# A change to a kernel

A Trainium2 kernel in raw Bass. Each change is traced through the code before it is run; then its result is given, and at the end why.

## The inputs

From the reference program:

~~~python
D_MODEL = 2048
BATCH = 1
SEQ = 256
DEPTH = 1
D_RNN = 2048
RNN_BLOCKS = 16
RNN_BLOCK_W = D_RNN // RNN_BLOCKS
CONV_W = 4
LRU_C = 8.0
HEAD_DIM = 128
HEADS_PER_GROUP = 8
DILATED_GROUPS = ((128, 1), (512, 4), (2048, 16))
N_GROUPS = len(DILATED_GROUPS)
N_ATTN_HEADS = N_GROUPS * HEADS_PER_GROUP
D_QKV = N_ATTN_HEADS * HEAD_DIM
D_ATTN_OUT = HEADS_PER_GROUP * HEAD_DIM
ATTN_BLOCK = 128
ROPE_THETA = 500000.0
ROT_DIM = HEAD_DIM // 4
NORM_EPS = 1e-6
SPLIT_SIZES = (D_RNN, D_RNN, D_QKV, D_QKV, D_QKV, D_ATTN_OUT, D_MODEL, D_MODEL)
D_IN_TOTAL = 2 * D_RNN + 3 * D_QKV + D_ATTN_OUT + 2 * D_MODEL
DEPTH_2 = 2
CHUNK = 64
Q_BLOCK = 128
EPS = 1e-6
N_BRANCH = 3
BRANCH_WIDTH = D_MODEL // 2
A_NOPE = 128
A_ROPE = 64
A_V = 128
A_HEADS = BRANCH_WIDTH // A_V
A_Q_RANK = D_MODEL // 4
A_KV_RANK = D_MODEL // 8
A_ROPE_THETA = 10000.0
B_DK = 64
B_DV = 128
B_HEADS = BRANCH_WIDTH // B_DV
B_ROT = B_DK // 4
B_ROPE_THETA = 500000.0
C_DH = 128
C_LEFT_CHUNKS = 8
def setup_inputs(seed=0):
    out = dict(first_inputs(seed))
    for name, value in second_inputs(seed + 1).items():
        if name != "x":
            out[name + "_2"] = value
    return out
def setup_inputs(seed=0):
    import zlib
    import numpy as np
    out = dict(_drawn_inputs(seed))
    spreads = {}
    factors = {'b_rg': 8.0,
     'b_ig': 8.0,
     'ln_post_g': 3.62,
     'g_pre_2': 6.128,
     'a_g_cq_2': 8.0,
     'a_g_ckv_2': 8.0,
     'a_g_q_2': 8.0,
     'a_g_k_2': 8.0,
     'b_g_q_2': 8.0,
     'b_g_k_2': 8.0,
     'b_lam_2': 3.01,
     'b_g_sub_2': 8.0,
     'c_g_q_2': 8.0,
     'c_g_k_2': 8.0,
     'c_rel_bias_2': 6.784}
    for name, (base, spread) in spreads.items():
        noise = np.random.default_rng([zlib.crc32(name.encode()), seed]).standard_normal(out[name].shape)
        drawn = base * np.exp(spread * noise) if base else spread * noise
        out[name] = jnp.asarray(drawn.astype(out[name].dtype))
    for name, factor in factors.items():
        out[name] = (out[name] * factor).astype(out[name].dtype)
    return out
~~~

## The kernel

This version passes the check below. Parts that the changes do not touch are left out, as marked.

~~~python
from contextlib import ExitStack
import numpy as np
import concourse.bass as bass
from concourse import mybir
F32 = mybir.dt.float32
F32R = mybir.dt.float32r
ALU = mybir.AluOpType
ACT = mybir.ActivationFunctionType
AX = mybir.AxisListType
P = 128
S = 256
D = 2048
NT = D // P
UC = 2048
CH = 256
NCH = D // CH
PAIRS = 4
SM = S + P
EPS = 1e-6
LRU_C = 8.0
RNN_X, RNN_G, QKV, D_QKV = 0, 2048, 4096, 3072
Q1, K1, V1 = QKV, QKV + D_QKV, QKV + 2 * D_QKV
Z1 = QKV + 3 * D_QKV
G_RNN, G_ATT = Z1 + 1024, Z1 + 1024 + D
D_IN1 = G_ATT + D
A_CQ, A_CKV, A_KR, A_Z = 0, 512, 768, 832
B_Q = A_Z + 1024
B_K, B_V, B_Z = B_Q + 1024, B_Q + 2048, B_Q + 3072
C_Q = B_Q + 4096
C_K, C_V, C_Z = C_Q + 1024, C_Q + 2048, C_Q + 3072
GATE = C_Q + 4096
D_IN2 = GATE + 3 * D
V_PRE, V_CW, V_CB, V_BR, V_BI, V_LAM, V_POST, N_V1 = 0, 16, 80, 96, 112, 128, 144, 160
W_PRE, W_CQ, W_CKV, W_AQN, W_AQR, W_AKN, W_AKR = 0, 16, 20, 22, 23, 24, 25
W_BQ, W_BK, W_BS, W_QC, W_KC, W_LI, W_1LI, N_V2 = 26, 27, 28, 29, 30, 31, 32, 33
T_C, T_S, T_R, T_M, N_TAB = 0, 256, 512, 640, 640 + 1152
def events(text):
    out = []
    for word in text.split():
        what = word.rstrip("0123456789-")
        first, _, last = word[len(what):].partition("-")
        out += [(what, j) for j in range(int(first or 0), int(last or first or 0) + 1)]
    return out
EVENTS = {
# ... lines 45 to 49 left out
ACT_EVENTS = EVENTS | {
# ... lines 51 to 53 left out
DVE_EVENTS = {
# ... lines 55 to 59 left out
MAPS = {"1": 3, "A": 1, "B": 2, "C": 1}
SCALE = {"1": 128 ** -0.5, "A": 192 ** -0.5, "B": 64 ** -0.5, "C": 128 ** -0.5}
def units(kind):
    return sum(e[0] == "u" for e in EVENTS[kind])
def chunk_of_unit(kind):
    if kind == "A":
        return {0: [0, 1], 1: [2, 3], 3: [4], 5: [5]}
    return {j: [j // 2] for j in range(1, units(kind), 2)}
CHUNKS = {"1": 12, "A": 6, "B": 6, "C": 6}
U_RX, U_RG, U_GR, U_YR, U_P1 = 0, 16, 32, 48, 64
C_RX, C_RG, C_GR, C_YR, C_P1 = 0, 8, 16, 24, 32
U_YA = U_P1 + PAIRS * units("1")
C_YA = C_P1 + PAIRS * CHUNKS["1"]
U_WO, C_WO = U_YA + 8, C_YA + 8
U_L, C_L = U_WO + 16, C_WO + 8
LU_A0, LC_A0 = 0, 0
LU = {"A": 16}
LC = {"A": 8}
LU_BR, LC_BR = {}, {}
# ... lines 79 to 83 left out
LU_WO, LC_WO = LU_BR["C"] + 8, LC_BR["C"] + 8
LU_N, LC_N = LU_WO + 16, LC_WO + 8
PI = {"A": 0, "B": 1, "C": 2}
G_YR, G_YA, G_L, G_N = 0, NCH, 2 * NCH, 3 * NCH
class Steps:
    def __init__(self, eng, sem):
        self.eng, self.sem, self.base, self.n = eng, sem, 0, 0
    def done(self, ins):
        ins.then_inc(self.sem, 1)
        self.n += 1
        self.eng.wait_ge(self.sem, self.base + self.n)
    def loop(self, i, per):
        saved = (self.base, self.n)
        self.base, self.n = self.base + self.n + i * per, 0
        return saved, per
    def end(self, mark, times):
        (base, n), per = mark
        assert self.n == per, f"this body takes {self.n} steps, not {per}"
        self.base, self.n = base, n + per * times
def build(nc, xT, w_in, w_gate, w_rnn, w_att, w_o, w_in2, w_uq, w_ukv, w_br, w_out2,
          vec1, vec2, blam, consts, tabs, bias_c, outT):
    ctx = ExitStack()
    with ctx:
        def sb(name, cols, dt=F32):
            return ctx.enter_context(nc.sbuf_tensor(name, [P, cols], dt))
        def sem(name):
            return ctx.enter_context(nc.semaphore(name))
        raw = sb("raw", 2 * UC)
# ... lines 112 to 124 left out
        pg = ctx.enter_context(nc.psum_tensor("pg", [P, 4 * 512], F32))
        pa = ctx.enter_context(nc.psum_tensor("pa", [P, 4 * 512], F32))
        hl4 = hl[:, :].rearrange("p (s h n) -> p s h n", s=2, h=2)
# ... lines 128 to 152 left out
        eps = sm[:, 0:1]
        lam = sm[:, 1:2]
        lam2 = sm[:, 2:4]
        nmax_, lsum_, rsum_, lamr = sm[:, 4:8], sm[:, 8:12], sm[:, 12:16], sm[:, 16:20]
        zero = sm[:, 20:21]
        cl, ncl = sm[:, 24:40], sm[:, 40:56]
        sp_t = [sm[:, 56 + 16 * j:72 + 16 * j] for j in range(6)]
        raw_landed = [sem("raw_landed0"), sem("raw_landed1")]
        x_landed = [sem(f"x_landed{q}") for q in range(4)]
        vec_landed, tab_landed, rw_landed, lam_landed, out_stored = (
            sem(n) for n in ("vec_landed", "tab_landed", "rw_landed", "lam_landed", "out_stored"))
        hi_done, lo_done, unit_done = sem("hi_done"), sem("lo_done"), sem("unit_done")
        corr_copied, evac_done = sem("corr_copied"), sem("evac_done")
        act_steps, dve_steps, pool_steps = sem("act_steps"), sem("dve_steps"), sem("pool_steps")
        n_sq, n_sum, n_mean, n_rs, n_val, n_hi, h_even, h_odd = (
            sem(n) for n in ("n_sq", "n_sum", "n_mean", "n_rs", "n_val", "n_hi", "h_even", "h_odd"))
# ... lines 169 to 176 left out
        scores_done, max_ready, exp_done, probs_ready, tr_done, pt_ready, pv_done = (
            sem(n) for n in ("scores_done", "max_ready", "exp_done", "probs_ready", "tr_done", "pt_ready",
                             "pv_done"))
        o_ready, o_hi, u_ready = sem("o_ready"), sem("o_hi"), sem("u_ready")
        osq_ready, on_done, or_ready = sem("osq_ready"), sem("on_done"), sem("or_ready")
        a_sq, a_sum, a_rs, a_val, a_hi, a_ready, a_rot, kr_ready, a_zs, a_zdone = (
            sem(n) for n in ("a_sq", "a_sum", "a_rs", "a_val", "a_hi", "a_ready", "a_rot", "kr_ready", "a_zs",
                             "a_zdone"))
        kr_landed = [sem("kr_landed0"), sem("kr_landed1")]
        lam_prod, lam_exp = sem("lam_prod"), sem("lam_exp")
        merged, mix_hi, mix_ready = sem("merged"), sem("mix_hi"), sem("mix_ready")
        block = ctx.enter_context(nc.Block())
        def after(step, first, count, stride=2):
            return {first + stride * q: [(step, q)] for q in range(count)}
        def merge(*parts):
            return {c: [w for part in parts for w in part.get(c, [])] for c in range(2 * NCH)}
# ... lines 193 to 198 left out
        def rec(q):
            b = 8 * (q % 3)
            return w3[:, b:b + 4, :], w3[:, b + 4:b + 8, :], x3[:, 4 * (q % 2):4 * (q % 2) + 4, :], m3[:, quarters[q], :]
# ... lines 202 to 204 left out
        def pi_of(kind, l, p):
            return p if kind == "1" else 4 + 12 * l + 4 * PI[kind] + p
        def rot_of(kind, l, p):
            return 2 * p if kind == "1" else 8 + 8 * l + 4 * PI[kind] + p
        def n_of(l, p):
            return 8 * l + 2 * p
        def sums_of(j):
            return nt3[:, 4 + 2 * j:6 + 2 * j, :]
        def score_bank(kind, e):
            return e if kind in "AC" else 0
        def score_cols(kind, e):
            return (sc_1 if kind == "1" else sc_l)[:, SM * score_bank(kind, e):][:, 0:SM * MAPS[kind]]
        def transposed(kind, e):
            if kind == "1":
                return pa3[:, 0:3, 0:SM], pt_1.rearrange("p (m n) -> p m n", m=3)
            if kind == "B" or e == 0:
                return pa3[:, 2:3, 0:SM], pt_l.unsqueeze(1)
            return pa3[:, 0:1, 0:SM], nt3[:, 2:4, :].rearrange("p t n -> p (t n)")[:, 0:SM].unsqueeze(1)
        def weighted(kind, e):
            return pa3[:, 3 if e == 0 else 1 if kind in "AC" else 2, 0:S]
        def head_stats(kind, e):
            n = 2 * score_bank(kind, e)
            return nmax_[:, n:], lsum_[:, n:], rsum_[:, n:]
        def softmax_parts(kind, e):
            nm = MAPS[kind]
            sc = score_cols(kind, e)
            if kind == "1":
                maps = sc.rearrange("p (m n) -> p m n", m=nm)
                return [maps[:, :, 0:S], maps[:, :, S:SM]]
            return [sc[:, SM * m + a:SM * m + b] for m in range(nm) for a, b in ((0, S), (S, SM))]
        @block.sync
        def _(sp):
            x_in = xT.rearrange("(t p) n -> p t n", p=P)
            for q in range(4):
                sp.dma_start(x3[:, quarters[q], :], x_in[:, quarters[q], :]).then_inc(x_landed[q], 16)
            sp.dma_start(cst[:, :], consts).then_inc(vec_landed, 16)
            sp.dma_start(v1[:, :], vec1).then_inc(vec_landed, 16)
            def load(u, j, src, n=UC):
                sp.wait_ge(lo_done, u + 1)
                k = src.shape[0] // P
                sp.dma_start(raw[:, j % 2 * UC:j % 2 * UC + n].rearrange("p (k n) -> p k n", k=k),
                             src.rearrange("(k p) n -> p k n", p=P)).then_inc(raw_landed[j % 2], 16)
            def wide(u, j, w, col, k0=0):
                load(u, j, w[bass.ds(k0, 1024), bass.ds(col, CH)])
            def product(w, col, u0, first=0, end=NCH):
                with sp.Fori(first, end) as i:
                    for j in range(2):
                        wide(u0 + 2 * i + j, j, w, col + i * CH, 1024 * j)
            def half_product(w, u0):
                with sp.Fori(0, NCH // 2) as i:
                    for j in range(2):
                        wide(u0 + 2 * i + j, j, w, (2 * i + j) * CH)
            def rnn_weights(h):
                if h:
                    sp.wait_ge(rc_mm, 8)
                for j in range(2):
                    sp.dma_start(x3[:, 8 + 4 * j:12 + 4 * j, :].rearrange("p t n -> p (t n)"),
                                 w_gate[j, :, 1024 * h:1024 * h + 1024]).then_inc(rw_landed, 16)
# ... lines 263 to 285 left out
            with sp.Fori(0, 2) as l:
                ul = U_L + l * LU_N
                wl = w_in2[bass.ds(l * D, D), :]
                def wide2(u, j, col, k0):
                    load(u, j, w_in2[bass.ds(l * D + k0, 1024), bass.ds(col, CH)])
                sp.wait_ge(u_ready, 2 * (PAIRS + 12 * l))
                sp.dma_start(v2[:, :], vec2[bass.ds(l * P, P), :]).then_inc(vec_landed, 16)
                sp.dma_start(nt3[:, 9, :], blam[bass.ds(l * P, P), :]).then_inc(lam_landed, 16)
                cols = [A_CQ, A_CQ + CH, A_CKV, A_KR] + [A_Z + CH * j for j in range(4)]
                for c, col in enumerate(cols):
                    for j in range(2):
                        if c == 3:
                            sp.wait_ge(lo_done, ul + 2 * c + j + 1)
                            src = w_in2[bass.ds(l * D + 1024 * j, 1024), bass.ds(col, 64)]
                            dst = raw[:, j * UC:j * UC + UC].rearrange("p (k n) -> p k n", k=8)
                            for e, landed in enumerate((raw_landed[j], kr_landed[j])):
                                sp.dma_start(dst[:, :, 64 * e:64 * e + 64],
                                             src.rearrange("(k p) n -> p k n", p=P)).then_inc(landed, 16)
                            continue
                        wide2(ul + 2 * c + j, j, col, 1024 * j)
                    if c == 0:
                        sp.dma_start(tab[:, :], tabs[1]).then_inc(tab_landed, 16)
                with sp.Fori(0, PAIRS) as p:
                    u = ul + LU["A"] + p * units("A")
                    load(u, 0, w_uq[bass.ds(l * 512, 512), bass.ds(p * 384, 384)], 4 * 384)
                    load(u + 1, 1, w_ukv[bass.ds(l * 256, 256), bass.ds(p * 512, 512)], 2 * 512)
                    for j in range(4):
                        wide2(u + 2 + j, j, GATE + (2 * p + j // 2) * CH, 1024 * (j % 2))
                def branch(kind):
                    with sp.Fori(0, NCH // 2) as i:
                        for j in range(2):
                            load(ul + LU_BR[kind] + 2 * i + j, j,
                                 w_br[bass.ds((l * 3 + PI[kind]) * 1024, 1024), bass.ds((2 * i + j) * CH, CH)])
                branch("A")
                for kind, q0 in (("B", B_Q), ("C", C_Q)):
# ... lines 321 to 323 left out
                    with sp.Fori(0, PAIRS) as p:
                        u = ul + LU[kind] + p * units(kind)
                        for part in range(4):
                            for j in range(2):
                                wide2(u + 2 * part + j, j, q0 + 1024 * part + p * CH, 1024 * j)
                            if part == 2 and kind == "C":
                                sp.wait_ge(u_ready, 2 * (PAIRS + 12 * l + 8) + 2 * p)
                                sp.dma_start(tab[:, T_M:T_M + 768],
                                             bias_c[bass.ds((l * PAIRS + p) * P, P), :]).then_inc(tab_landed, 16)
                        for j in range(4):
                            wide2(u + 8 + j, j, GATE + PI[kind] * D + (2 * p + j // 2) * CH, 1024 * (j % 2))
                    branch(kind)
                with sp.Fori(0, NCH) as i:
                    for j in range(2):
                        load(ul + LU_WO + 2 * i + j, j, w_out2[bass.ds(l * D + 1024 * j, 1024), bass.ds(i * CH, CH)])
            for j in range(2):
                load(U_L + 2 * LU_N + j, j, w_out2[0:P, 0:CH], CH)
            x_out = outT.rearrange("(t p) n -> p t n", p=P)
            for q in range(4):
                sp.wait_ge(evac_done, C_L + 2 * LC_N + 2 - 2 * (3 - q))
                sp.dma_start(x_out[:, quarters[q], :], x3[:, quarters[q], :]).then_inc(out_stored, 16)
            sp.wait_ge(out_stored, 64)
            sp.wait_ge(raw_landed[1], 8 * (U_L + 2 * LU_N) + 16)
        @block.tensor
        def _(pe):
            def mm(out, lhsT, rhs, start, stop):
                return nc.tensor.matmul(out, lhsT, rhs, start=start, stop=stop, skip_group_check=True)
            def split_view(j, n):
                return [hl4[:, j % 2, h, :].rearrange("p (k n) -> p k n", n=n) if UC % n == 0 else
                        hl4[:, j % 2, h, 0:UC // n * n].rearrange("p (k n) -> p k n", n=n) for h in range(2)]
            def feature_major(bank, wh, wl, op, ks, start, stop, base=0):
                for n, k in enumerate(ks):
                    mm(pg3[:, bank, :], wh[:, k - base], op[:, k, :], start and n == 0, False)
                    ins = mm(pg3[:, bank, S:], wl[:, k - base], op[:, k, 0:S], False, stop and n == len(ks) - 1)
                return ins
            def token_major(bank, tok, hiw, low, both, op, ks, start, stop):
                for n, k in enumerate(ks):
                    mm(pg3[:, bank, :], op[:, k, tok * P:tok * P + P], both[:, n], start and n == 0, False)
                    ins = mm(pg3[:, bank, S:], op[:, k, S + tok * P:S + tok * P + P], hiw[:, n], False,
                             stop and n == len(ks) - 1)
                return ins
            def both_view(j, n):
                return hl4[:, j % 2, :, :].rearrange("p h (k n) -> p k h n", n=n)
            def by_parts(j, cj, op, base, parts, first, last):
                wh, wl = split_view(j, CH)
                for n, (wait, ks) in enumerate(parts):
                    wait()
                    for s in range(2):
                        cs = slice(s * P, s * P + P)
                        ins = feature_major(2 * (cj % 2) + s, wh[:, :, cs], wl[:, :, cs], op, ks, first and n == 0,
                                            last and n == len(parts) - 1, base)
                ins.then_inc(unit_done, 1)
            def unit(u, j, c, cj, op, first, last, form="f", subs=2, parts=None):
                pe.wait_ge(lo_done, u + 3)
                if first:
                    pe.wait_ge(evac_done, c + 1)
                base = 0 if first else 8
                ks = range(base, base + 8)
                if parts is not None:
                    by_parts(j, cj, op, base, parts, first, last)
                    return
                wh, wl = split_view(j, CH)
                for s in range(subs):
                    bank = 2 * (cj % 2) + s
                    if form == "f":
                        cs = slice(s * P, s * P + P)
                        ins = feature_major(bank, wh[:, :, cs], wl[:, :, cs], op, ks, first, last, base)
                    else:
                        ins = token_major(bank, s, wh, wl, both_view(j, CH), op, ks, first, last)
                ins.then_inc(unit_done, 1)
            def product(u0, c0, op, ready):
                with pe.Fori(0, NCH // 2) as i:
                    for j in range(2):
                        for k in range(2):
                            unit(u0 + 4 * i + 2 * j + k, k, c0 + 2 * i + j, j, op, k == 0, k == 1,
                                 parts=by_quarters(k, ready) if j == 0 else None)
            def by_quarters(k, ready):
                return [(lambda q=q: ready(q), range(4 * q, 4 * q + 4)) for q in (2 * k, 2 * k + 1)]
            def h_split(n):
                return lambda q: pe.wait_ge(h_odd if q % 2 else h_even, 2 * n + q // 2 + 1)
            def half_chunk(u, j, c, op, parts):
                pe.wait_ge(lo_done, u + 3)
                pe.wait_ge(evac_done, c + 1)
                by_parts(j, j, op, 0, parts, True, True)
            def half_product(u0, c0, count):
                parts = [(lambda: pe.wait_ge(u_ready, count - 2), range(6)), (lambda: pe.wait_ge(u_ready, count), (6, 7))]
                with pe.Fori(0, NCH // 2) as i:
                    for j in range(2):
                        half_chunk(u0 + 2 * i + j, j, c0 + 2 * i + j, u3, parts)
            def norm_sum(k):
                pe.wait_ge(n_sum, 9 * k + 9)
                for t in range(2):
                    ins = nc.tensor.matmul(pa3[:, 3, 0:S], ones, sq_sum[:, t, :], start=t == 0, stop=t == 1)
                ins.then_inc(n_mean, 1)
            def norm_sum_tiles(k):
                for t in range(NT):
                    if t % 4 == 0:
                        pe.wait_ge(n_sq, 4 * k + t // 4 + 1)
                    ins = nc.tensor.matmul(pa3[:, 3, 0:S], ones, m3[:, t, :], start=t == 0, stop=t == NT - 1)
                ins.then_inc(n_mean, 1)
            def recurrence_gates(q):
                pe.wait_ge(rc_conv, q + 1)
                pe.wait_ge(rw_landed, 32 * (q // 2 + 1))
                for k in range(4):
                    t = 4 * (q % 2) + k
                    if q:
                        pe.wait_ge(rc_sig, 4 * q + k - 3)
                    for j in range(2):
                        w = xres[:, (8 + 4 * j) * S:(12 + 4 * j) * S]
                        ins = nc.tensor.matmul(pa3[:, k, j * S:j * S + S], w[:, t * P:t * P + P], x3[:, t, :],
                                               start=True, stop=True, skip_group_check=True)
                    ins.then_inc(rc_mm, 1)
# ... lines 436 to 457 left out
            def squares_sum(kind):
                red = blk if kind == "B" else ones
                for b in range(2):
                    ins = nc.tensor.matmul(pa3[:, b, :], red, nt3[:, 2 * b:2 * b + 2, :].rearrange("p t n -> p (t n)"),
                                           start=True, stop=True)
                if kind == "A":
                    ins = nc.tensor.matmul(pa3[:, 2, 0:S], blk, nt3[:, 4, :], start=True, stop=True)
                ins.then_inc(norm_done, 1)
# ... lines 466 to 484 left out
            def transposes(kind, e):
                sc, (out, _) = score_cols(kind, e), transposed(kind, e)
                for m in range(3 if kind == "1" else 1):
                    for b, col in enumerate((S, 0, P)):
                        ins = nc.tensor.transpose(out[:, m, b * P:b * P + P], sc[:, SM * m + col:SM * m + col + P],
                                                  ident)
                ins.then_inc(tr_done, 1)
            def weighted_values(kind, e):
                es = slice(e * P, e * P + P)
                nm = 3 if kind == "1" else 1
                for m in range(nm):
                    pt = transposed(kind, e)[1][:, m, :]
                    va, vb = (v_1[:, t, m, es] if kind == "1" else v_l[:, t, es] for t in range(2))
                    nc.tensor.matmul(weighted(kind, e), va, pt[:, 0:S], start=m == 0, stop=False, skip_group_check=True)
                    ins = nc.tensor.matmul(weighted(kind, e)[:, P:S], vb, pt[:, S:SM], start=False, stop=m == nm - 1,
                                           skip_group_check=True)
                ins.then_inc(pv_done, 1)
            def pair(kind, l, p, u, c):
                pi = pi_of(kind, l, p)
                for what, j in EVENTS[kind]:
                    if what == "u":
                        if kind == "A" and j == 0:
                            pe.wait_ge(a_ready, l + 1)
                            pe.wait_ge(lo_done, u + 3)
                            pe.wait_ge(evac_done, c + 2)
                            wh, wl = split_view(0, 384)
                            for e in range(2):
                                cs = slice(P * e, P * e + P)
                                feature_major(e, wh[:, :, cs], wl[:, :, cs], u3[:, 8:12], range(4), True, True)
                            feature_major(2, wh[:, :, S:384], wl[:, :, S:384], u3[:, 8:12], range(4), True, True).then_inc(unit_done, 1)
                        elif kind == "A" and j == 1:
                            pe.wait_ge(lo_done, u + 4)
                            pe.wait_ge(evac_done, c + 4)
                            wh, wl = (w[:, 0:2] for w in split_view(1, 512))
                            for e in range(2):
                                cs = slice(S * e, S * e + P)
                                feature_major(e, wh[:, :, cs], wl[:, :, cs], u3[:, 12:14], range(2), True, True)
                            vh = wh.rearrange("p k (e n) -> p k e n", e=2)[:, :, :, P:S]
# ... lines 523 to 573 left out
            with pe.Fori(0, 2) as l:
# ... lines 575 to 590 left out
                for kind in "ABC":
                    with pe.Fori(0, PAIRS) as p:
                        pair(kind, l, p, ul + LU[kind] + p * units(kind), cl_ + LC[kind] + p * CHUNKS[kind])
                    half_product(ul + LU_BR[kind], cl_ + LC_BR[kind], 2 * (PAIRS + 12 * l + 4 * PI[kind] + PAIRS))
                product(ul + LU_WO, cl_ + LC_WO, h3, lambda q: pe.wait_ge(mix_ready, 4 * l + 5 + q))
                norm_sum(1 + l)
        @block.scalar
        def _(act):
            steps = Steps(act, act_steps)
            def hi(u0, j):
                act.wait_ge(raw_landed[j % 2], 8 * u0 + 16 * (j // 2 + 1))
                if not (isinstance(u0, int) and u0 + j < 2):
                    act.wait_ge(unit_done, u0 + j - 1)
                nc.scalar.activation(hl4[:, j % 2, 0, :], raw[:, j % 2 * UC:j % 2 * UC + UC], ACT.Copy)\
                    .then_inc(hi_done, 1)
            def copy_corr(u_last, c, cj, n=2):
                act.wait_ge(unit_done, u_last + 1)
                act.wait_ge(evac_done, c + 1)
                b = 2 * (cj % 2)
                nc.scalar.activation(cr[:, cj % 2, 0:n, :], pg3[:, b:b + n, S:], ACT.Copy).then_inc(corr_copied, 1)
            def product(u0, c0, gates=None):
                with act.Fori(0, NCH // 2) as i:
                    if gates is not None:
                        gate_sigmoid(i, c0, gates)
                    for j in range(2):
                        hi(u0 + 4 * i, 2 * j + 2)
                        copy_corr(u0 + 4 * i + 2 * j + 1, c0 + 2 * i + j, j)
                        hi(u0 + 4 * i, 2 * j + 3)
            def half_product(u0, c0, g0, last):
                with act.Fori(0, NCH // 2) as i:
                    for j in range(2):
                        copy_corr(u0 + 2 * i + j, c0 + 2 * i + j, j)
                        hi(u0 + 2 * i, j + 2)
                        if j == 0:
                            gate_sigmoid(i, c0, g3)
                    if last:
                        act.wait_ge(merged, g0 + 2 * i + 2 + 2)
                        nc.scalar.activation(h3[:, bass.ds(4 * i, 4), 0:S], m3[:, bass.ds(4 * i, 4), :], ACT.Copy)\
                            .then_inc(mix_hi, 1)
            def exp_table():
                act.preload_act_table_set("natural_log_exp_and_others")
            def rsqrt(out, mean, scale, sem_=None):
                steps.done(nc.scalar.activation(out, mean, ACT.Ln, bias=eps, scale=scale))
                ins = nc.scalar.activation(out, out, ACT.Exp, scale=-0.5)
                if sem_ is not None:
                    ins.then_inc(sem_, 1)
            def squares(q):
                nc.scalar.activation(m3[:, quarters[q], :], x3[:, quarters[q], :], ACT.Square).then_inc(n_sq, 1)
            def norm_scale(n):
                act.wait_ge(n_mean, n + 1)
                rsqrt(scale, pa3[:, 3, 0:S], 1.0 / D, n_rs)
            def split_h(n):
                for q in range(4):
                    act.wait_ge(n_val, 4 * n + q + 1)
                    nc.scalar.activation(h3[:, quarters[q], 0:S], m3[:, quarters[q], :], ACT.Copy).then_inc(n_hi, 1)
            def gate_sigmoid(i, c0, gates):
                act.wait_ge(evac_done, c0 + 2)
                gt = gates[:, bass.ds(4 * i, 4), :]
                nc.scalar.activation(gt, gt, ACT.Sigmoid).then_inc(g_sig, 1)
            def recurrence(step, q):
# ... lines 651 to 682 left out
                elif step == "split":
                    act.wait_ge(rc_val, q + 1)
                    nc.scalar.activation(u3[:, halves[q], 0:S], m3[:, halves[q], :], ACT.Copy).then_inc(rc_hi, 1)
            exp_table()
            for q in range(4):
# ... lines 688 to 705 left out
            def exponentials(kind, e, hd):
                nmax, lsum, _ = head_stats(kind, e)
                act.wait_ge(max_ready, hd + 1)
                for n, part in enumerate(softmax_parts(kind, e)):
                    ins = nc.scalar.activation(part, part, ACT.Exp, bias=nmax[:, n:n + 1], accum_out=lsum[:, n:n + 1])
                ins.then_inc(exp_done, 1)
            def split_o(kind, p, e, hd):
                act.wait_ge(o_ready, hd + 1)
                o = (o_1 if kind == "1" else o_l)[e].unsqueeze(1)
                nc.scalar.activation(u3[:, bass.ds(2 * p + e, 1), 0:S], o, ACT.Copy).then_inc(o_hi, 1)
            def pair(kind, l, p, u, c):
                pi = pi_of(kind, l, p)
                ends = chunk_of_unit(kind)
                for what, j in ACT_EVENTS[kind]:
                    hd = 2 * pi + j
                    if what == "u":
                        for cc in ends.get(j, []):
                            copy_corr(u + j, c + cc, cc, 1 if kind == "A" and cc == 1 else 2)
                        hi(u, j + 2)
                        if (kind in "BC" and j == 3) or (kind == "A" and j == 1):
                            n = 5 if kind == "A" else 4
                            act.wait_ge(evac_done, c + (4 if kind == "A" else 2) + 2)
                            if kind == "A":
                                act.wait_ge(kr_ready, l + 1)
                            act.wait_ge(u_ready, 2 * pi)
# ... lines 731 to 745 left out
                    elif what == "t":
# ... lines 747 to 749 left out
                        src, dst = transposed(kind, j)
                        nc.scalar.activation(dst, src, ACT.Copy).then_inc(pt_ready, 1)
                    elif what == "p" and kind == "B":
                        act.wait_ge(pv_done, hd + 1)
# ... lines 754 to 772 left out
            with act.Fori(0, 2) as l:
                ul, cl_ = U_L + l * LU_N, C_L + l * LC_N
                layer = steps.loop(l, ACT_LAYER_STEPS)
                split_h(1 + l)
                act.wait_ge(lam_prod, l + 1)
                nc.scalar.activation(lam2, lam2, ACT.Exp).then_inc(lam_exp, 1)
                for c in range(8):
                    for j in range(2):
                        if c == 2:
                            act.wait_ge(kr_landed[j], 16 * l + 16)
                        hi(ul, 2 * c + j + 2)
                    copy_corr(ul + 2 * c + 1, cl_ + c, c, 1 if c == 3 else 2)
                    if c == 3:
                        act.wait_ge(evac_done, cl_ + 4 + 2)
                        nc.scalar.activation(m3[:, 6:12, :], m3[:, 0:6, :], ACT.Square)
                        nc.scalar.activation(m3[:, 12, :], kr, ACT.Square).then_inc(a_sq, 1)
                    if c == 5:
# ... lines 790 to 793 left out
                        act.wait_ge(a_val, l + 1)
                        nc.scalar.activation(u3[:, 8:14, 0:S], m3[:, 6:12, :], ACT.Copy).then_inc(a_hi, 1)
                act.preload_act_table(ACT.Sigmoid)
                act.wait_ge(evac_done, cl_ + 8 + 2)
# ... lines 798 to 809 left out
            steps.end(layer, 2)
        @block.vector
        def _(dve):
            steps = Steps(dve, dve_steps)
            tt, stt = nc.vector.tensor_tensor, nc.vector.scalar_tensor_tensor
            def lo(u0, j):
                dve.wait_ge(hi_done, u0 + j + 1)
                if not (isinstance(u0, int) and u0 + j < 2):
                    dve.wait_ge(unit_done, u0 + j - 1)
                tt(hl4[:, j % 2, 1, :], raw[:, j % 2 * UC:j % 2 * UC + UC], hl4[:, j % 2, 0, :].bitcast(F32),
                   ALU.subtract).then_inc(lo_done, 1)
            def join(c, cj, out, n=2):
                dve.wait_ge(corr_copied, c + 1)
                b = 2 * (cj % 2)
                return tt(out, pg3[:, b:b + n, 0:S], cr[:, cj % 2, 0:n, :], ALU.add)
            def store(c, cj, out, n=2):
                join(c, cj, out, n).then_inc(evac_done, 1)
            def product(u0, c0, dest):
                with dve.Fori(0, NCH // 2) as i:
                    for j in range(2):
                        lo(u0 + 4 * i, 2 * j + 2)
                        store(c0 + 2 * i + j, j, dest[:, bass.ds(4 * i + 2 * j, 2), :])
                        lo(u0 + 4 * i, 2 * j + 3)
            def sums(c, cj, g):
                dve.wait_ge(merged, g + 1)
                store(c, cj, sums_of(cj))
            def gated_half_product(u0, c0, g0):
                with dve.Fori(0, NCH // 2) as i:
                    for j in range(2):
                        sums(c0 + 2 * i + j, j, g0 + 2 * i + j)
                        lo(u0 + 2 * i, j + 2)
            def added_product(u0, c0):
                with dve.Fori(0, NCH // 2) as i:
                    mark = steps.loop(i, 2)
                    for j in range(2):
                        lo(u0 + 4 * i, 2 * j + 2)
                        t, xt = cr[:, j, :, :], x3[:, bass.ds(4 * i + 2 * j, 2), :]
                        steps.done(join(c0 + 2 * i + j, j, t))
                        tt(xt, xt, t, ALU.add).then_inc(evac_done, 1)
                        lo(u0 + 4 * i, 2 * j + 3)
                steps.end(mark, NCH // 2)
            def norm_tiles(src, gain, q):
                for t in range(4 * q, 4 * q + 4):
                    ins = stt(m3[:, t, :], src[:, t, :], gain[:, t:t + 1], scale, ALU.mult, ALU.mult)
                return ins
            def norm(n, gain, h):
                dve.wait_ge(n_rs, n + 1)
                for q in range(4):
                    norm_tiles(x3, gain, q).then_inc(n_val, 1)
                    if q % 2:
                        dve.wait_ge(n_hi, 4 * h + q)
                        hq = h3[:, quarters[q - 1], :]
                        tt(hq[:, :, S:], m3[:, quarters[q - 1], :], hq[:, :, 0:S].bitcast(F32), ALU.subtract).then_inc(h_even, 1)
            def decay():
                la = v1[:, V_LAM:V_LAM + 16]
# ... lines 865 to 879 left out
                nc.vector.tensor_scalar(cl, q, -LRU_C, None, ALU.mult)
                nc.vector.tensor_scalar(ncl, q, LRU_C, None, ALU.mult).then_inc(sp_done, 1)
            def convolution(q):
                _, _, xc, mq = rec(q)
# ... lines 884 to 899 left out
            def recurrence(step, q):
                r, i, _, mq = rec(q)
                if step == "conv":
                    convolution(q)
                elif step == "e":
                    dve.wait_ge(rc_a2, q + 1)
                    stt(mq, rec_a2, 1.0, mq, ALU.add, ALU.mult).then_inc(rc_e, 1)
                elif step == "scan":
                    dve.wait_ge(rc_b, q + 1)
                    for k in range(4):
                        ins = nc.vector.tensor_tensor_scan(mq[:, k, :], r[:, k, :], i[:, k, :], 0.0, ALU.mult, ALU.add)
                    ins.then_inc(rc_scan, 1)
            nc.vector.memset(eps, EPS).then_inc(lo_done, 2)
            nc.vector.memset(zero, 0.0).then_inc(evac_done, 2)
            nc.vector.memset(lam, 0.0).then_inc(merged, 2)
            dve.wait_ge(vec_landed, 32)
            lo(0, 0)
            norm(0, v1[:, V_PRE:V_PRE + NT], 0)
            lo(0, 1)
# ... lines 919 to 936 left out
            def over(table, n):
                return table.unsqueeze(1).broadcast_to([P, n, S])
            def rotate(x, partner, tmp, n, semaphore):
                tt(tmp, partner, over(tab[:, T_S:T_S + S], n), ALU.mult)
                steps.done(tt(x, x, over(tab[:, T_C:T_C + S], n), ALU.mult))
                tt(x, x, tmp, ALU.add).then_inc(semaphore, 1)
# ... lines 943 to 1041 left out
            PAIR_STEPS = {"1": 7, "A": 5, "B": 12, "C": 5}
            def pairs(kind, l, u0, c0):
                with dve.Fori(0, PAIRS) as p:
                    dve.wait_ge(merged, G_YA + 2 if kind == "1" else G_L + l * G_N + NCH * PI[kind] + 2)
                    mark = steps.loop(p, PAIR_STEPS[kind])
                    pair(kind, l, p, u0 + p * units(kind), c0 + p * CHUNKS[kind])
                steps.end(mark, PAIRS)
# ... lines 1049 to 1057 left out
            with dve.Fori(0, 2) as l:
# ... lines 1059 to 1065 left out
                steps.done(tt(prod, lv[:, :, 0, :], lv[:, :, 1, :], ALU.mult))
                nc.vector.tensor_reduce(lam2, prod, AX.X, ALU.add).then_inc(lam_prod, 1)
                dve.wait_ge(lam_exp, l + 1)
                steps.done(tt(lam, lam2[:, 0:1], lam2[:, 1:2], ALU.subtract))
# ... lines 1070 to 1094 left out
        def _(pool):
# ... lines 1096 to 1116 left out
            def split_h(n):
                for q in (1, 3):
                    pool.wait_ge(n_hi, 4 * n + q + 1)
                    hq = h3[:, quarters[q], :]
                    tt(hq[:, :, S:], m3[:, quarters[q], :], hq[:, :, 0:S].bitcast(F32), ALU.subtract).then_inc(h_odd, 1)
            def chunk_squares(n, c0, x):
                nc.gpsimd.memset(sq_sum, 0.0).then_inc(n_sum, 1)
                with pool.Fori(0, NCH // 2) as i:
                    mark = steps.loop(i, 2)
                    for j in range(2):
                        pool.wait_ge(evac_done, c0 + 2 * i + j + 3)
                        pool.wait_ge(n_sum, 9 * n + 1 + 2 * i + j)
                        xt = x[:, bass.ds(4 * i + 2 * j, 2), :]
                        steps.done(tt(sq_new, xt, xt, ALU.mult))
                        tt(sq_sum, sq_sum, sq_new, ALU.add).then_inc(n_sum, 1)
                steps.end(mark, NCH // 2)
            def recurrence(step, q):
# ... lines 1134 to 1148 left out
                else:
                    pool.wait_ge(rc_hi, q + 1)
                    uh = u3[:, halves[q], :]
                    tt(uh[:, :, S:], m3[:, halves[q], :], uh[:, :, 0:S].bitcast(F32), ALU.subtract).then_inc(ru_ready, 1)
            def split_heads(kind, l):
                with pool.Fori(0, PAIRS) as p:
                    for e in range(2):
                        pool.wait_ge(o_hi, 2 * pi_of(kind, l, p) + e + 1)
                        ut, o = u3[:, bass.ds(2 * p + e, 1), :], (o_1 if kind == "1" else o_l)[e].unsqueeze(1)
                        tt(ut[:, :, S:], o, ut[:, :, 0:S].bitcast(F32), ALU.subtract).then_inc(u_ready, 1)
            split_h(0)
            for step, q in rec_pool:
# ... lines 1161 to 1174 left out
ACT_PAIR_STEPS = {"A": 2, "B": 3, "C": 1}
ACT_LAYER_STEPS = 4 + PAIRS * sum(ACT_PAIR_STEPS.values())
LAYER_STEPS = 5 + PAIRS * (5 + 12 + 5) + NCH // 2 * 2
def tables():
# ... lines 1179 to 1181 left out
    out = np.zeros((3, P, N_TAB), np.float32)
    def rope(n, first, half, inv):
        ang = pos[:, None] * inv[None, :].astype(np.float32)
        cos, sin = np.cos(ang).T, np.sin(ang).T
        out[n, :, T_C:T_C + S] = np.where(out[n, :, T_C:T_C + S] == 0, 1, out[n, :, T_C:T_C + S])
        for a, sign, other in ((first, -1.0, first + half), (first + half, 1.0, first)):
            out[n, a:a + half, T_C:T_C + S] = cos
            out[n, a:a + half, T_S:T_S + S] = sin
            for i in range(half):
                out[n, other + i, T_R + a + i] = sign
    def mask(ok):
        m = np.where(ok, 0.0, -1e30).astype(np.float32)
        return np.concatenate([m[P:S, :], m[0:P, 0:P]], axis=1)
    half = 16
# ... lines 1196 to 1205 left out
def kernel(**inputs):
# ... lines 1207 to 1209 left out
    def tiles(v):
        return v.reshape(-1, P).T
    def one(v):
        return np.tile(v, P // v.shape[0])[:, None]
# ... lines 1214 to 1220 left out
    for l in range(2):
# ... lines 1222 to 1228 left out
        blam.append(np.tile(g["b_lam"].reshape(1, -1), (P, 1)))
# ... lines 1230 to 1248 left out
    args = [nc.dram_tensor(n, v.shape, F32, kind="ExternalInput").ap() for n, v in arrays.items()]
    args.append(nc.dram_tensor("out", (D, S), F32, kind="ExternalOutput").ap())
# ... lines 1251 to 1254 left out
~~~

## The check

Each version is built for the chip and then run in the instruction-level simulator with its race detector on. The run must end, and the outputs must be finite and agree with the reference within bounds. A version can fail by a data race, a semaphore race, a deadlock, NaN or inf, wrong values, a read of memory that it has not written, or a refusal by the build. The simulator fills memory that was never written with NaN and refuses most reads of bytes that still belong to an earlier tile. The race detector takes semaphore waits and drains, with what follows from them, as order. Queue order serves between TensorE's matmuls and transposes, except in the row-tile case below; on another engine it does not order a compute instruction's write after an earlier compute instruction's read, whatever the distance. It also counts as data races, when nothing orders them, two engines on one PSUM bank and 32-partition quadrant, reads included; two matmuls from different row tiles of one tiling mode into one bank and quadrant; and two Pool instructions in which different Q7 cores both read or both write the same 16 partitions, the cores being counted from each operand's start partition. A wait on an engine's compute instruction covers its earlier compute instructions. Most reads of SBUF or PSUM bytes last written under another tensor's name are refused, padding included.

## Change 1, to the kernel above

~~~diff
--- before.py
+++ after.py
@@ -157,7 +157,7 @@
         zero = sm[:, 20:21]
         cl, ncl = sm[:, 24:40], sm[:, 40:56]
         sp_t = [sm[:, 56 + 16 * j:72 + 16 * j] for j in range(6)]
-        raw_landed = [sem("raw_landed0"), sem("raw_landed1")]
+        raw_landed = [[sem(f"raw_landed{j}{h}") for h in range(2)] for j in range(2)]
         x_landed = [sem(f"x_landed{q}") for q in range(4)]
         vec_landed, tab_landed, rw_landed, lam_landed, out_stored = (
             sem(n) for n in ("vec_landed", "tab_landed", "rw_landed", "lam_landed", "out_stored"))
@@ -182,7 +182,7 @@
         a_sq, a_sum, a_rs, a_val, a_hi, a_ready, a_rot, kr_ready, a_zs, a_zdone = (
             sem(n) for n in ("a_sq", "a_sum", "a_rs", "a_val", "a_hi", "a_ready", "a_rot", "kr_ready", "a_zs",
                              "a_zdone"))
-        kr_landed = [sem("kr_landed0"), sem("kr_landed1")]
+        kr_landed = [[sem(f"kr_landed{j}{h}") for h in range(2)] for j in range(2)]
         lam_prod, lam_exp = sem("lam_prod"), sem("lam_exp")
         merged, mix_hi, mix_ready = sem("merged"), sem("mix_hi"), sem("mix_ready")
         block = ctx.enter_context(nc.Block())
@@ -210,6 +210,8 @@
             return 8 * l + 2 * p
         def sums_of(j):
             return nt3[:, 4 + 2 * j:6 + 2 * j, :]
+        def half_of(h):
+            return slice(h * UC // 2, (h + 1) * UC // 2)
         def score_bank(kind, e):
             return e if kind in "AC" else 0
         def score_cols(kind, e):
@@ -240,10 +242,13 @@
             sp.dma_start(cst[:, :], consts).then_inc(vec_landed, 16)
             sp.dma_start(v1[:, :], vec1).then_inc(vec_landed, 16)
             def load(u, j, src, n=UC):
-                sp.wait_ge(lo_done, u + 1)
-                k = src.shape[0] // P
-                sp.dma_start(raw[:, j % 2 * UC:j % 2 * UC + n].rearrange("p (k n) -> p k n", k=k),
-                             src.rearrange("(k p) n -> p k n", p=P)).then_inc(raw_landed[j % 2], 16)
+                k, half = src.shape[0] // (2 * P), src.shape[0] // 2
+                for h in range(2):
+                    sp.wait_ge(lo_done, 2 * u + h + 1)
+                    a = j % 2 * UC + h * n // 2
+                    sp.dma_start(raw[:, a:a + n // 2].rearrange("p (k n) -> p k n", k=k),
+                                 src[half * h:half * h + half, :].rearrange("(k p) n -> p k n", p=P))\
+                        .then_inc(raw_landed[j % 2][h], 16)
             def wide(u, j, w, col, k0=0):
                 load(u, j, w[bass.ds(k0, 1024), bass.ds(col, CH)])
             def product(w, col, u0, first=0, end=NCH):
@@ -295,12 +300,14 @@
                 for c, col in enumerate(cols):
                     for j in range(2):
                         if c == 3:
-                            sp.wait_ge(lo_done, ul + 2 * c + j + 1)
                             src = w_in2[bass.ds(l * D + 1024 * j, 1024), bass.ds(col, 64)]
                             dst = raw[:, j * UC:j * UC + UC].rearrange("p (k n) -> p k n", k=8)
-                            for e, landed in enumerate((raw_landed[j], kr_landed[j])):
-                                sp.dma_start(dst[:, :, 64 * e:64 * e + 64],
-                                             src.rearrange("(k p) n -> p k n", p=P)).then_inc(landed, 16)
+                            for h in range(2):
+                                sp.wait_ge(lo_done, 2 * (ul + 2 * c + j) + h + 1)
+                                for e, landed in enumerate((raw_landed[j][h], kr_landed[j][h])):
+                                    sp.dma_start(dst[:, 4 * h:4 * h + 4, 64 * e:64 * e + 64],
+                                                 src[512 * h:512 * h + 512, :].rearrange("(k p) n -> p k n", p=P))\
+                                        .then_inc(landed, 16)
                             continue
                         wide2(ul + 2 * c + j, j, col, 1024 * j)
                     if c == 0:
@@ -337,13 +344,14 @@
                     for j in range(2):
                         load(ul + LU_WO + 2 * i + j, j, w_out2[bass.ds(l * D + 1024 * j, 1024), bass.ds(i * CH, CH)])
             for j in range(2):
-                load(U_L + 2 * LU_N + j, j, w_out2[0:P, 0:CH], CH)
+                load(U_L + 2 * LU_N + j, j, w_out2[0:2 * P, 0:CH], 2 * CH)
             x_out = outT.rearrange("(t p) n -> p t n", p=P)
             for q in range(4):
                 sp.wait_ge(evac_done, C_L + 2 * LC_N + 2 - 2 * (3 - q))
                 sp.dma_start(x_out[:, quarters[q], :], x3[:, quarters[q], :]).then_inc(out_stored, 16)
             sp.wait_ge(out_stored, 64)
-            sp.wait_ge(raw_landed[1], 8 * (U_L + 2 * LU_N) + 16)
+            for h in range(2):
+                sp.wait_ge(raw_landed[1][h], 8 * (U_L + 2 * LU_N) + 16)
         @block.tensor
         def _(pe):
             def mm(out, lhsT, rhs, start, stop):
@@ -374,7 +382,7 @@
                                             last and n == len(parts) - 1, base)
                 ins.then_inc(unit_done, 1)
             def unit(u, j, c, cj, op, first, last, form="f", subs=2, parts=None):
-                pe.wait_ge(lo_done, u + 3)
+                pe.wait_ge(lo_done, 2 * u + 6)
                 if first:
                     pe.wait_ge(evac_done, c + 1)
                 base = 0 if first else 8
@@ -402,7 +410,7 @@
             def h_split(n):
                 return lambda q: pe.wait_ge(h_odd if q % 2 else h_even, 2 * n + q // 2 + 1)
             def half_chunk(u, j, c, op, parts):
-                pe.wait_ge(lo_done, u + 3)
+                pe.wait_ge(lo_done, 2 * u + 6)
                 pe.wait_ge(evac_done, c + 1)
                 by_parts(j, j, op, 0, parts, True, True)
             def half_product(u0, c0, count):
@@ -505,7 +513,7 @@
                     if what == "u":
                         if kind == "A" and j == 0:
                             pe.wait_ge(a_ready, l + 1)
-                            pe.wait_ge(lo_done, u + 3)
+                            pe.wait_ge(lo_done, 2 * u + 6)
                             pe.wait_ge(evac_done, c + 2)
                             wh, wl = split_view(0, 384)
                             for e in range(2):
@@ -513,7 +521,7 @@
                                 feature_major(e, wh[:, :, cs], wl[:, :, cs], u3[:, 8:12], range(4), True, True)
                             feature_major(2, wh[:, :, S:384], wl[:, :, S:384], u3[:, 8:12], range(4), True, True).then_inc(unit_done, 1)
                         elif kind == "A" and j == 1:
-                            pe.wait_ge(lo_done, u + 4)
+                            pe.wait_ge(lo_done, 2 * u + 8)
                             pe.wait_ge(evac_done, c + 4)
                             wh, wl = (w[:, 0:2] for w in split_view(1, 512))
                             for e in range(2):
@@ -597,12 +605,17 @@
         @block.scalar
         def _(act):
             steps = Steps(act, act_steps)
-            def hi(u0, j):
-                act.wait_ge(raw_landed[j % 2], 8 * u0 + 16 * (j // 2 + 1))
+            def hi(u0, j, short=False):
+                landed = 8 * u0 + 16 * (j // 2 + 1)
                 if not (isinstance(u0, int) and u0 + j < 2):
                     act.wait_ge(unit_done, u0 + j - 1)
-                nc.scalar.activation(hl4[:, j % 2, 0, :], raw[:, j % 2 * UC:j % 2 * UC + UC], ACT.Copy)\
-                    .then_inc(hi_done, 1)
+                for h in range(2):
+                    act.wait_ge(raw_landed[j % 2][h], landed)
+                    if short and h == 0:
+                        act.wait_ge(raw_landed[j % 2][1], landed)
+                    a = half_of(h)
+                    nc.scalar.activation(hl4[:, j % 2, 0, a], raw[:, bass.ds(j % 2 * UC + a.start, UC // 2)], ACT.Copy)\
+                        .then_inc(hi_done, 1)
             def copy_corr(u_last, c, cj, n=2):
                 act.wait_ge(unit_done, u_last + 1)
                 act.wait_ge(evac_done, c + 1)
@@ -721,7 +734,7 @@
                     if what == "u":
                         for cc in ends.get(j, []):
                             copy_corr(u + j, c + cc, cc, 1 if kind == "A" and cc == 1 else 2)
-                        hi(u, j + 2)
+                        hi(u, j + 2, short=kind == "A" and j >= 4)
                         if (kind in "BC" and j == 3) or (kind == "A" and j == 1):
                             n = 5 if kind == "A" else 4
                             act.wait_ge(evac_done, c + (4 if kind == "A" else 2) + 2)
@@ -779,8 +792,9 @@
                 for c in range(8):
                     for j in range(2):
                         if c == 2:
-                            act.wait_ge(kr_landed[j], 16 * l + 16)
-                        hi(ul, 2 * c + j + 2)
+                            for h in range(2):
+                                act.wait_ge(kr_landed[j][h], 16 * l + 16)
+                        hi(ul, 2 * c + j + 2, short=c == 7)
                     copy_corr(ul + 2 * c + 1, cl_ + c, c, 1 if c == 3 else 2)
                     if c == 3:
                         act.wait_ge(evac_done, cl_ + 4 + 2)
@@ -813,11 +827,13 @@
             steps = Steps(dve, dve_steps)
             tt, stt = nc.vector.tensor_tensor, nc.vector.scalar_tensor_tensor
             def lo(u0, j):
-                dve.wait_ge(hi_done, u0 + j + 1)
                 if not (isinstance(u0, int) and u0 + j < 2):
                     dve.wait_ge(unit_done, u0 + j - 1)
-                tt(hl4[:, j % 2, 1, :], raw[:, j % 2 * UC:j % 2 * UC + UC], hl4[:, j % 2, 0, :].bitcast(F32),
-                   ALU.subtract).then_inc(lo_done, 1)
+                for h in range(2):
+                    dve.wait_ge(hi_done, 2 * (u0 + j) + h + 1)
+                    a = half_of(h)
+                    tt(hl4[:, j % 2, 1, a], raw[:, bass.ds(j % 2 * UC + a.start, UC // 2)],
+                       hl4[:, j % 2, 0, a].bitcast(F32), ALU.subtract).then_inc(lo_done, 1)
             def join(c, cj, out, n=2):
                 dve.wait_ge(corr_copied, c + 1)
                 b = 2 * (cj % 2)
@@ -909,7 +925,7 @@
                     for k in range(4):
                         ins = nc.vector.tensor_tensor_scan(mq[:, k, :], r[:, k, :], i[:, k, :], 0.0, ALU.mult, ALU.add)
                     ins.then_inc(rc_scan, 1)
-            nc.vector.memset(eps, EPS).then_inc(lo_done, 2)
+            nc.vector.memset(eps, EPS).then_inc(lo_done, 4)
             nc.vector.memset(zero, 0.0).then_inc(evac_done, 2)
             nc.vector.memset(lam, 0.0).then_inc(merged, 2)
             dve.wait_ge(vec_landed, 32)
~~~

### Trace

1. The diff, hunk by hunk.
- `raw_landed` and `kr_landed` become 2x2 semaphores `[j][h]`, four more in all.
- `half_of(h)`: columns 0:1024 or 1024:2048 of a slot.
- `load`: two DMAs, half h at `a = j % 2 * UC + h * n // 2`, length n/2, after `lo_done >= 2u+h+1`.
- `c == 3` load: per h, k rows 4h:4h+4, on `raw_landed[j][h]` and `kr_landed[j][h]`.
- Tail dummy load: 256 rows, n = 512. The final wait covers both `raw_landed[1][h]`.
- TensorE waits: `u + 3` becomes `2u + 6`, `u + 4` becomes `2u + 8`.
- `hi`: two copies; `short` adds a wait on half 1 before the first copy.
- Callers: `short` for kind A with j >= 4, and for c == 7. The `kr_landed` wait covers both halves.
- `lo`: two subtracts, each after `hi_done >= 2(u0+j)+h+1`.
- The seed of `lo_done` goes from 2 to 4.

2. Counting `lo_done`. After half h of unit v it reads 4 + 2v + h + 1 = 2v+h+5. TensorE needs both halves of unit u: 2u+6, which matches `unit` and `half_chunk`. For A, j == 1 the unit is u+1: 2(u+1)+6 = 2u+8, matching. `load(u)` half h waits 2u+h+1 = 2(u-2)+h+5, that is half h of unit u-2, the previous user of the slot. For u = 0, 1 the values 1 to 4 are met by the seed; u = 2 waits 5 and 6, the two halves of `lo(0, 0)`. The counts agree.

3. Counting `hi_done`. Half h of unit v raises it to 2v+h+1, the value `lo` waits for. That subtract therefore follows the ScalarE read of the same fixed half of `raw`, and a wait on it covers both readers of that half. The `unit_done >= u0+j-1` wait still precedes both halves on both engines, so overwriting `hl4` stays ordered after TensorE's reads.

4. Full units, n = 2048. `wide`: src has 1024 rows, k = 4, half = 512; DMA h writes columns 1024h:1024h+1024 of the slot as 4 x 256. This equals `half_of(h)`, and k rows 0-3 then 4-7 give the old layout. Each unit adds 16 to each `raw_landed[j][h]`, so `8 * u0 + 16 * (j // 2 + 1)` keeps its value: unit 0 gives 16, unit 2 gives 32. Can two DMAs be in flight on one semaphore? The next DMA on `[j][h]` waits for `lo` half h of the earlier unit, which follows the wait on the earlier DMA. One DMA at a time.

5. The `c == 3` load. dst is 8 x 256; half h writes k 4h:4h+4, columns 0:128 of each, inside columns 1024h:1024h+1024. It waits 2u+h+1 with u = ul+6+j. ScalarE at c == 2 runs `hi(ul, 6 + j)` after both `kr_landed[j][h] >= 16l+16`. Each such semaphore gets one DMA per layer: 16, then 32. Ordered on both sides.

6. Short unit, `load(u, 0, w_uq[...], 4 * 384)`, n = 1536. k = 2, half = 256 rows. DMA 0 writes columns 0:768, DMA 1 writes 768:1536. The layout stays 4 x 384, as `split_view(0, 384)` reads it. DMA 1 crosses the boundary at 1024.
Read side: copy h = 0 reads 0:1024 and needs both DMAs. `short` supplies the wait. At c == 7, `hi(ul, 16)` and `hi(ul, 17)` are units ul+LU["A"] and the next, the short units of pair 0. With four `wide2` loads, A has 6 units, so j = 4, 5 give `hi(u, 6)`, `hi(u, 7)`, the short units of the next pair; for p = 3 they are full branch units and the extra wait is harmless.
Write side: does DMA 1 overwrite bytes still being read? It waits 2u+2, half 1 of unit u-2, after the wait 2u+1 for half 0. Both halves of unit u-2 are read out. DMA 0 writes only 0:768, inside half 0. Closed.

7. The unit after the short one, u+2 in slot 0. DMA 0 writes 0:1024 after `lo` half 0 of unit u, which follows a copy that waited on both landings through `short`; the overlap 768:1024 with the old DMA 1 is ordered. DMA 1 writes 1024:2048 after `lo` half 1 of unit u. Can `short` deadlock? DMA 1 of unit u needs only `lo` half 1 of u-2, which needs `hi` of u-2, earlier on the ScalarE queue. No cycle.

8. `load(u + 1, 1, w_ukv[...], 2 * 512)`, n = 1024. k = 1, half = 128 rows. DMA 0 writes 0:512 and DMA 1 writes 512:1024 of slot 1, both inside fixed half 0; `short` is set for this unit (step 6). Copy h = 1 reads 1024:2048, left by unit u-1 and already landed; its next writer waits for `lo` half 1 of this unit. Those bytes were written under the name `raw`.

9. Tail loads, U = U_L + 2·LU_N, `w_out2[0:2 * P, 0:CH], 2 * CH`. n = 512, k = 1, half = 128. DMA 0 writes slot columns 0:256, DMA 1 writes 256:512. Both lie inside fixed half 0, as in step 8. Who reads them? ScalarE `product` on its last trip, i = 3, j = 1, runs `hi(u0 + 12, 4)` and `hi(u0 + 12, 5)`, units u0+16 and u0+17. The call for the WO product is in left-out lines, which the diff does not alter; the printed `product` body passes no `short`, and `added_product` prints the matching `lo(u0 + 4 * i, 2 * j + 2)`. For l = 0 these units are full A0 loads. For l = 1, u0+16 = U, the tail loads.

10. Is the copy h = 0 of unit U ordered after DMA 1? It waits `unit_done >= U-1` and `raw_landed[0][0] >= 8U+16`, then reads `raw[:, 0:1024]`, including 256:512. DMA 1 increments only `raw_landed[0][1]`, which ScalarE awaits after the first copy. `unit_done` comes from TensorE work on unit U-2, earlier than either DMA. The Trainium skill, "DMA: Bandwidth & Descriptors", states that completion is not FIFO per issuing engine and that one DMA's semaphore says nothing of another's data; DMA 1 is moreover issued later, behind its own wait 2U+2. Nothing orders its write of 256:512 against the ScalarE read, nor against the first subtract of `lo`, which waits `unit_done >= U-1` and `hi_done >= 2U+1`. Slot 1 repeats this for unit U+1.

11. Remaining places. The final waits: slot 1 holds units 1, 3, ..., U+1, that is U/2+1 loads, 8U+16 on each half, matching. Slot 0's tail DMAs are awaited by `hi`. TensorE waits in left-out lines 523 to 573 are not printed. Four more semaphores are few against the 256 on the core, of which some are reserved. Engines, dtypes and memories of the operands are unchanged, and SBUF use does not grow.

12. Weighing. Counts, layouts and the short A units close. The tail units are short too and get no `short` wait. Their values are never consumed, so the outputs should be right, but the DMA write of columns 256:512 and the reads of 0:1024 have no semaphore between them on any schedule. The forecast is a data race on `raw`, met in the last trip of the second layer's output product.

Verdict before the run: it fails with a data race (chance of passing: 6 in 100).

### Result

The version failed with a data race.

~~~text
RaceCondition: Single-core race (core 0)
READ(raw) without proper synchronization with prior op WRITE(raw) that updates raw_landed01 to 4304, but this READ only waited on raw_landed01 >= 4288. The prior op is SDMA packets on HWDGE queue of SP (qSPDynamicHW) engines 0,1,2,3,4,5,6,7,8,9,10,11,12,13,14,15 (#1109 on engine 0).
Prior Instruction I-2250 :  SP DMACopy wait:S[lo_done]>=1074 out=[dt.float32@raw_set+256:[[4096, 128], [1, 256]]] in=[dt.float32@w_out2_set+262144:[[2048, 128], [1, 256]]] queue=qSPDynamicHW mode=Copy oob_is_err=True cce_op=AluOpType.bypass single_packet=False ant_dge_precooked=True  update:S[raw_landed01]+=16
Current Instruction I-9718 : ACT Activation wait:S[raw_landed00]>=R[Activation_tmp_9715] out=[dt.float32r@hl_set:[[8192, 128], [1, 1024]]] in=[dt.float32@raw_set:[[4096, 128], [1, 1024]], 0, 1, 0] func=ActivationFunctionType.Copy  update:S[hi_done]++1
~~~

## Trying a fix

Step 10 found this: with U = 536, the writer's wait 1074 is 2U+2, `raw_landed01` 4304 is 8U+16, and `raw_set+256` is the second tail DMA, read by the copy behind `raw_landed00`. The tail DMAs must cover the same halves as the copies, in both slots.

~~~diff
--- before.py
+++ after.py
@@ -345,5 +345,5 @@
                         load(ul + LU_WO + 2 * i + j, j, w_out2[bass.ds(l * D + 1024 * j, 1024), bass.ds(i * CH, CH)])
             for j in range(2):
-                load(U_L + 2 * LU_N + j, j, w_out2[0:2 * P, 0:CH], 2 * CH)
+                load(U_L + 2 * LU_N + j, j, w_out2[0:1024, 0:CH])
             x_out = outT.rearrange("(t p) n -> p t n", p=P)
             for q in range(4):
~~~

With n = 2048 the tail DMAs write columns 0:1024 and 1024:2048, so each copy waits for the one DMA whose bytes it reads. Every count stays, and the second DMA's wait for `lo_done` 2U+2 already protects the upper half. The source rows exist, and the tail values are never consumed. The race lay in the last trip of the last layer, so little code after it remains to hide another fault. Chance of passing: 93 in 100.

The patched version passed the check.

The pass confirms that no reported race remains with full-slot tail loads (not run on a chip). The patch cures the fault, as each tail DMA now covers the half its copy awaits. It gives up the small size of the tail loads: 1024 columns per DMA, not 256. "never consumed" rests partly on left-out TensorE lines. A `short` wait in ScalarE's `product` could also serve, but would bind every trip.

## Why change 1 failed

The rule comes from the code and the check: a read that may meet a DMA's write to the same bytes must be ordered against it; in this kernel a read that comes after the write gets that order from a wait on the DMA's semaphore, or from what follows from such a wait. In the original kernel each tail load was one DMA on the slot's one semaphore, which `hi` awaited.

The Trainium skill, "DMA: Bandwidth & Descriptors", states that a DMA's data is known to have landed only once its full semaphore increment has arrived. The racing DMA is issued after the one that the copy awaits, and nothing orders its write against that copy, so the two can overlap on a chip.

The trace in hindsight. Steps 9 and 10 decided it. Two clauses of step 10 are wrong, though its conclusion holds. TensorE's work on unit U-2 is not earlier than the tail DMAs: it waits `lo_done >= 2U+2`, the value that also releases DMA 1, so it may run beside them and orders neither. The DMA page is also cited too broadly: it says that a later DMA's semaphore does not cover the engines of an earlier DMA that the later one did not use. What decides here is that DMA 1 is issued after the awaited DMA 0.

Step 9 rested on the left-out call of `product` for the output weights; the message settles it. Step 12's "never consumed" rests on partly left-out TensorE lines. Step 11's doubt on the unprinted TensorE waits is settled for the simulator by the patched version. The slot 1 race of step 10 is not reported; the patched version removes it through the same full-slot load.

To carry over. When one load is split into halves with a semaphore each while the readers use fixed halves, compute the destination columns of every call with a non-default length, dummy tail loads included. Check that each reader is ordered against every DMA that writes into its range: after the write, by its own wait or by one that it follows, or before the DMA is issued.
